# A change to a kernel

A Trainium2 kernel in raw Bass for eight cores. Each change is traced through the code before it is run; then its result is given, and at the end why.

## The inputs

From the reference program:

~~~python
D_MODEL = 1024
BATCH = 1
SEQ = 1024
DEPTH = 1
HEAD_DIM = 64
N_Q_HEADS = 8
N_KV_HEADS = 2
GROUP = N_Q_HEADS // N_KV_HEADS
WINDOW = 128
BLOCK = 128
ATTN_WIDTH = N_Q_HEADS * HEAD_DIM
KV_WIDTH = N_KV_HEADS * HEAD_DIM
CONV_WIDTH_CH = 512
CONV_TAPS = 3
MIX_WIDTH = ATTN_WIDTH + CONV_WIDTH_CH
IN_WIDTH = ATTN_WIDTH + 2 * KV_WIDTH + 3 * CONV_WIDTH_CH
D_FF = 2816
EPS = 1e-6
NEG_INF = -1e30
kernel_name = "hybrid_swa_sink_shortconv_convffn"
_drawn_inputs = setup_inputs
def setup_inputs(seed: int = 0) -> dict:
    key = jax.random.key(seed)
    ks = jax.random.split(key, 16)
    f = jnp.float32
    L = DEPTH
    def gain(k, n):
        return jnp.ones((L, n), f) + 0.05 * jax.random.normal(k, (L, n), f)
    return {
        "x": jax.random.normal(ks[0], (BATCH, SEQ, D_MODEL), f),
        "attn_norm_w": gain(ks[1], D_MODEL),
        "w_in": jax.random.normal(ks[2], (L, D_MODEL, IN_WIDTH), f) * D_MODEL ** -0.5,
        "q_norm_w": gain(ks[3], HEAD_DIM),
        "k_norm_w": gain(ks[4], HEAD_DIM),
        "sinks": 0.5 * jax.random.normal(ks[5], (L, N_Q_HEADS), f),
        "conv_mix_w": jax.random.normal(ks[6], (L, CONV_TAPS, CONV_WIDTH_CH), f) * CONV_TAPS ** -0.5,
        "attn_out_norm_w": gain(ks[7], ATTN_WIDTH),
        "conv_out_norm_w": gain(ks[8], CONV_WIDTH_CH),
        "w_out": jax.random.normal(ks[9], (L, MIX_WIDTH, D_MODEL), f) * MIX_WIDTH ** -0.5,
        "ffn_norm_w": gain(ks[10], D_MODEL),
        "w_up": jax.random.normal(ks[11], (L, D_MODEL, 2 * D_FF), f) * D_MODEL ** -0.5,
        "ffn_conv_w": jax.random.normal(ks[12], (L, CONV_TAPS, 2 * D_FF), f) * CONV_TAPS ** -0.5,
        "w_down": jax.random.normal(ks[13], (L, D_FF, D_MODEL), f) * D_FF ** -0.5,
    }
def setup_inputs(seed=0):
    import zlib
    import numpy as np
    out = dict(_drawn_inputs(seed))
    spreads = {}
    factors = {'sinks': 8.0}
    for name, (base, spread) in spreads.items():
        noise = np.random.default_rng([zlib.crc32(name.encode()), seed]).standard_normal(out[name].shape)
        drawn = base * np.exp(spread * noise) if base else spread * noise
        out[name] = __import__('jax').numpy.asarray(drawn.astype(out[name].dtype))
    for name, factor in factors.items():
        out[name] = (out[name] * factor).astype(out[name].dtype)
    return out
~~~

## The kernel

This version passes the check below.

~~~python
import numpy as np
import concourse.bass as bass
from concourse import mybir
from contextlib import ExitStack
P = 128
CORES = 8
F32 = mybir.dt.float32
F32R = mybir.dt.float32r
ALU = mybir.AluOpType
ACT = mybir.ActivationFunctionType
D = 1024
SEQ = 1024
OWN = SEQ // CORES
HD = 64
NQ = 8
NKV = 2
GROUP = NQ // NKV
WINDOW = 128
CONV = 512
FF = 2816
TAPS = 3
EPS = 1e-6
NEG = -1e30
KT = D // P
NC = CONV // P
NF = FF // P
LOOK = TAPS - 1
FW = OWN + LOOK
CW = OWN + 2 * LOOK
BACK = LOOK + WINDOW - 1
KW = OWN + BACK
F0 = KW - FW
C0 = KW - CW
G_F = 0
G_Q = G_F + KT
G_K = G_Q + 1
G_A = G_K + 1
G_C = G_A + GROUP
T_MIX = G_C + NC
T_FF = T_MIX + NC * TAPS
SINK = T_FF + 2 * NF * TAPS
SINK_H = SINK + NQ
NCOEF = SINK_H + 1
IDENT = 0
MASK = IDENT + P
MASK_H = MASK + 2 * P
NCONST = MASK_H + BACK
TILE_K, TILE_V, TILE_Q, TILE_C = 0, 1, 2, 2 + GROUP
N_IN = TILE_C + 3 * NC
N_OUT = KT
TILE_OUT = N_IN
TILE_UP = TILE_OUT + N_OUT
CHUNK = 2 * KT * P
PAIRS = KT // 2
HEAD_X = 2 * KW
HEAD = HEAD_X + 4 * P
SINGLE = 3
SLOTS = 8
OUT_PARTS = [slice(0, 512), slice(512, 768), slice(768, D)]
LAG = 2
RING = LAG + 2
def chunk_order():
    order = [("tiles", t) for t in range(TILE_Q, TILE_UP, 2)]
    for i in range(NF // 2):
        order += [("tiles", TILE_UP + 4 * i), ("tiles", TILE_UP + 4 * i + 2), ("down", 2 * i)]
    return order
ORDER = chunk_order()
CHUNK_OF = {key: n for n, key in enumerate(ORDER)}
def build(nc):
    first_d = nc.dram_tensor("x_k_v_first", (P, KT + HEAD), F32, kind="ExternalInput").ap()
    head_d = nc.dram_tensor("x_k_v", (PAIRS - 1, P, HEAD), F32, kind="ExternalInput").ap()
    single_d = nc.dram_tensor("single_tiles", (2 * SINGLE, P, KT * P), F32, kind="ExternalInput").ap()
    coef_d = nc.dram_tensor("coef", (P, NCOEF), F32, kind="ExternalInput").ap()
    const_d = nc.dram_tensor("const", (P, NCONST), F32, kind="ExternalInput").ap()
    w_d = nc.dram_tensor("weights", (len(ORDER) - SINGLE, P, CHUNK), F32, kind="ExternalInput").ap()
    out_d = nc.dram_tensor("out_rows", (OWN, D), F32, kind="ExternalOutput").ap()
    with ExitStack() as ctx:
        def sem(name):
            return ctx.enter_context(nc.semaphore(name))
        def sbuf(name, shape, dt=F32):
            return ctx.enter_context(nc.sbuf_tensor(name, shape, dt))
        ring = [sbuf(f"ring{i}", [P, CHUNK]) for i in range(SLOTS)]
        coef = sbuf("coef_sb", [P, NCOEF])
        const = sbuf("const_sb", [P, NCONST])
        ones = sbuf("ones", [P, P])
        head_ones = sbuf("head_ones", [P, P])
        eps = sbuf("eps", [P, 1])
        q_gain = sbuf("q_gain", [P, 1])
        head = sbuf("head", [P, KT + PAIRS * HEAD])
        xg = sbuf("xg", [P, KT, KW])
        xsq = sbuf("xsq", [P, KT, KW])
        x_sum = sbuf("x_sum", [P, KW])
        ln_x = sbuf("ln_x", [P, KW])
        r_x = sbuf("r_x", [P, KW])
        r_xx = sbuf("r_xx", [P, KW])
        k_raw = sbuf("k_raw", [P, KW])
        k_sq = sbuf("k_sq", [P, KW + 1])
        k_sq_hi = sbuf("k_sq_hi", [P, KW + 1], F32R)
        k_sq_lo = sbuf("k_sq_lo", [P, KW + 1], F32R)
        vT = sbuf("vT", [P, KW])
        v_tok = sbuf("v_tok", [P, 3, P])
        q_raw = sbuf("q_raw", [P, GROUP, FW])
        q_sq = sbuf("q_sq", [P, GROUP, FW])
        q_sq_hi = sbuf("q_sq_hi", [P, GROUP, FW], F32R)
        q_sq_lo = sbuf("q_sq_lo", [P, GROUP, FW], F32R)
        head_ones_r = sbuf("head_ones_r", [P, P], F32R)
        ln_k = sbuf("ln_k", [P, KW])
        r_k = sbuf("r_k", [P, KW])
        ln_q = sbuf("ln_q", [P, GROUP, FW])
        r_q = sbuf("r_q", [P, GROUP, FW])
        kn = sbuf("kn", [P, KW])
        qn = sbuf("qn", [P, GROUP, FW])
        qn_h = sbuf("qn_h", [P, P])
        prob = sbuf("prob", [P, NQ, 2 * P])
        probT = sbuf("probT", [P, 4, GROUP * P])
        mx = sbuf("mx", [P, NQ])
        top = sbuf("top", [P, NQ])
        negm = sbuf("negm", [P, NQ])
        sd = sbuf("sd", [P, NQ])
        es = sbuf("es", [P, NQ])
        den = sbuf("den", [P, NQ])
        dsum = sbuf("dsum", [P, NQ])
        rden = sbuf("rden", [P, NQ])
        HR = LOOK * GROUP
        HB = NKV * HR
        prob_h = sbuf("prob_h", [P, BACK])
        probT_h = sbuf("probT_h", [P, LOOK, HB])
        mx_h = sbuf("mx_h", [HB, 1])
        top_h = sbuf("top_h", [HB, 1])
        negm_h = sbuf("negm_h", [HB, 1])
        sd_h = sbuf("sd_h", [HB, 1])
        es_h = sbuf("es_h", [HB, 1])
        den_h = sbuf("den_h", [HB, 1])
        dsum_h = sbuf("dsum_h", [HB, 1])
        rden_h = sbuf("rden_h", [HB, 1])
        aT = sbuf("aT", [P, GROUP, FW])
        a_sq = q_sq
        a_pair = sbuf("a_pair", [P, 2, FW])
        ln_a = sbuf("ln_a", [P, FW])
        r_a = sbuf("r_a", [P, FW])
        c_sb = sbuf("c_sb", [P, 2, CW])
        cu = sbuf("cu", [P, 2, CW])
        cacc = sbuf("cacc", [P, 2, FW])
        y = sbuf("y", [P, NC, FW])
        y_sq = q_raw
        y_sum = sbuf("y_sum", [P, FW])
        ln_c = sbuf("ln_c", [P, FW])
        r_c = sbuf("r_c", [P, FW])
        mix = sbuf("mix", [P, KT, FW])
        x1 = sbuf("x1", [P, KT, FW])
        x1g = xg[:, :, 0:FW]
        x1_sq = xsq[:, :, 0:FW]
        x1_sum = sbuf("x1_sum", [P, FW])
        ln_f = sbuf("ln_f", [P, FW])
        r_f = sbuf("r_f", [P, FW])
        z = sbuf("z", [P, 2, FW])
        acc_g = sbuf("acc_g", [P, 2, OWN])
        acc_u = sbuf("acc_u", [P, 2, OWN])
        silu_g = sbuf("silu_g", [P, 2, OWN])
        gated = sbuf("gated", [P, 2, OWN])
        act_hi = sbuf("act_hi", [P, RING, OWN], F32R)
        act_lo = sbuf("act_lo", [P, RING, OWN], F32R)
        wd_hi = sbuf("wd_hi", [P, RING, D], F32R)
        wd_lo = sbuf("wd_lo", [P, RING, D], F32R)
        def x_pair(i):
            return head[:, KT + i * HEAD:KT + i * HEAD + HEAD_X].rearrange("p (k t) -> p k t", t=KW)
        def x_slice(k):
            return x_pair(k // 2)[:, k % 2, :]
        def kv_weights(tile, k):
            first = KT + k // 2 * HEAD + HEAD_X + (2 * tile + k % 2) * P
            return head[:, first:first + P]
        out_sb = prob[:, :, :].rearrange("p h s -> p (h s)")[:, 0:D]
        ident = const[:, IDENT:IDENT + P]
        bank = [ctx.enter_context(nc.psum_tensor(f"bank{i}", [P, 512], F32)) for i in range(8)]
        SC = bank[3:7]
        MISC = bank[7]
        def proj_bank(n):
            return SC[3] if n == 3 else bank[n if n < 3 else (n - 1) % 3]
        PV = [SC[0], SC[2]]
        OUT_BANK = [3, 4, 7, 0, 1, 2, 3, 4]
        UP = bank[0:5]
        SUM_F = bank[5]
        DOWN = bank[6:8]
        BACK_TURNED = MISC[:, 2 * P:4 * P].rearrange("p (q c) -> p q c", c=P)
        QUAD = 32
        GRID = P // QUAD
        x1_quads = probT[:, :, :].rearrange("p f c -> p (f c)")[:, 0:D].rearrange("p (m t) -> p m t", t=OWN)
        residual = out_sb.rearrange("p (m e) -> p m e", e=P)
        slot_in = [sem(f"slot_in{i}") for i in range(SLOTS)]
        single_in = [sem(f"single_in{n}") for n in range(SINGLE)]
        head_in = [sem(f"head_in{i}") for i in range(PAIRS)]
        coef_in = sem("coef_in")
        const_in = sem("const_in")
        out_stored = sem("out_stored")
        set_up = sem("set_up")
        back_zeroed = sem("back_zeroed")
        ones_set = sem("ones_set")
        q_gain_set = sem("q_gain_set")
        x_gained = sem("x_gained")
        x_squared = sem("x_squared")
        x_added = sem("x_added")
        x_summed = sem("x_summed")
        x_ln = sem("x_ln")
        x_rms = sem("x_rms")
        rxx_out = sem("rxx_out")
        tile_done = sem("tile_done")
        proj_read = sem("proj_read")
        v_turned = sem("v_turned")
        v_out = sem("v_out")
        k_squared = sem("k_squared")
        q_squared = sem("q_squared")
        qk_sq_hi = sem("qk_sq_hi")
        qk_sq_lo = sem("qk_sq_lo")
        head_ones_rounded = sem("head_ones_rounded")
        qk_summed = sem("qk_summed")
        qk_ln = sem("qk_ln")
        qk_rms = sem("qk_rms")
        qk_normed = sem("qk_normed")
        scores_done = sem("scores_done")
        masked = sem("masked")
        shift = sem("shift")
        exps = sem("exps")
        denom = sem("denom")
        divided = sem("divided")
        prob_turned = sem("prob_turned")
        probT_out = sem("probT_out")
        pv_done = [sem(f"pv_done{n}") for n in range(3)]
        attn_out = sem("attn_out")
        attn_squared = sem("attn_squared")
        attn_added = sem("attn_added")
        attn_summed = sem("attn_summed")
        attn_ln = sem("attn_ln")
        attn_rms = sem("attn_rms")
        mix_attn_out = sem("mix_attn_out")
        conv_chain = sem("conv_chain")
        y_squared = sem("y_squared")
        y_added = sem("y_added")
        y_summed = sem("y_summed")
        y_ln = sem("y_ln")
        y_rms = sem("y_rms")
        mix_conv_out = sem("mix_conv_out")
        x1_out = sem("x1_out")
        x1_gained = sem("x1_gained")
        x1_squared = sem("x1_squared")
        x1_added = sem("x1_added")
        x1_summed = sem("x1_summed")
        x1_ln = sem("x1_ln")
        x1_rms = sem("x1_rms")
        z_out = sem("z_out")
        ff_chain = sem("ff_chain")
        silu_out = sem("silu_out")
        gated_out = sem("gated_out")
        act_hi_out = sem("act_hi_out")
        act_lo_out = sem("act_lo_out")
        wd_hi_out = sem("wd_hi_out")
        wd_lo_out = sem("wd_lo_out")
        down_done = sem("down_done")
        out_done = sem("out_done")
        x1_turned = sem("x1_turned")
        residual_in = sem("residual_in")
        out_copied = [sem(f"out_copied{n}") for n in range(len(OUT_PARTS))]
        def col(c):
            return coef[:, c:c + 1]
        def loaded(key):
            n = CHUNK_OF[key]
            return ring[n % SLOTS], slot_in[n % SLOTS], 16 * (n // SLOTS + 1)
        def conv_tile(j, part):
            return TILE_C + 3 * j + part
        block = ctx.enter_context(nc.Block())
        @block.sync
        def _(sp):
            sp.dma_start(head[:, 0:KT + HEAD], first_d).then_inc(head_in[0], 16)
            for i in range(1, PAIRS):
                sp.dma_start(head[:, KT + i * HEAD:KT + (i + 1) * HEAD], head_d[i - 1]).then_inc(head_in[i], 16)
            for n in range(SINGLE):
                sp.dma_start(ring[n][:, 0:KT * P], single_d[2 * n]).then_inc(single_in[n], 16)
                if n == 1:
                    sp.dma_start(const[:, :], const_d).then_inc(const_in, 16)
                sp.dma_start(ring[n][:, KT * P:CHUNK], single_d[2 * n + 1]).then_inc(slot_in[n], 16)
                if n == 0:
                    sp.dma_start(coef[:, :], coef_d).then_inc(coef_in, 16)
            for n in range(SINGLE, len(ORDER)):
                if n >= SLOTS:
                    kind, first = ORDER[n - SLOTS]
                    if kind == "tiles":
                        sp.wait_ge(tile_done, first + 2)
                    else:
                        sp.wait_ge(wd_hi_out, first + 2)
                        sp.wait_ge(wd_lo_out, first + 2)
                sp.dma_start(ring[n % SLOTS][:, :], w_d[n - SINGLE]).then_inc(slot_in[n % SLOTS], 16)
            sp.wait_ge(x1_turned, KT)
            for a in range(GRID):
                for b in range(GRID):
                    sp.dma_start(residual[QUAD * b:QUAD * (b + 1), :, QUAD * a:QUAD * (a + 1)],
                                 x1_quads[QUAD * a:QUAD * (a + 1), :, QUAD * b:QUAD * (b + 1)]).then_inc(residual_in, 16)
            for n in (1, 2):
                sp.wait_ge(out_copied[n], 1)
                sp.dma_start(out_d[:, OUT_PARTS[n]], out_sb[:, OUT_PARTS[n]]).then_inc(out_stored, 16)
            sp.wait_ge(out_stored, 16 * len(OUT_PARTS))
        @block.gpsimd
        def _(pool):
            pool.memset(eps[:, :], EPS)
            pool.memset(head_ones[:, :], 0.0).then_inc(set_up, 1)
            pool.wait_ge(set_up, 1)
            for h in range(2):
                pool.memset(head_ones[HD * h:HD * (h + 1), HD * h:HD * (h + 1)], 1.0).then_inc(set_up, 1)
            pool.wait_ge(set_up, 3)
            pool.memset(k_sq[:, KW:KW + 1], 0.0).then_inc(set_up, 1)
            pool.memset(qn_h[:, :], 0.0).then_inc(back_zeroed, 1)
            pool.memset(prob_h[:, :], 0.0).then_inc(back_zeroed, 1)
            def add_attn_squares(g):
                pool.wait_ge(attn_squared, g + 1)
                pool.tensor_tensor(a_pair[:, g, :], a_sq[:, 2 * g, :], a_sq[:, 2 * g + 1, :], ALU.add).then_inc(attn_added, 1)
            def join_attn_pairs():
                pool.wait_ge(attn_added, 2)
                pool.tensor_tensor(a_pair[:, 0, :], a_pair[:, 0, :], a_pair[:, 1, :], ALU.add).then_inc(attn_added, 1)
            for j in range(1, NC):
                if j == NC - 2:
                    for g in range(2):
                        add_attn_squares(g)
                    join_attn_pairs()
                pool.wait_ge(y_squared, j + 1)
                if j >= 2:
                    pool.wait_ge(y_added, j - 1)
                before = y_sq[:, 0, :] if j == 1 else y_sum[:, :]
                pool.tensor_tensor(y_sum[:, :], before, y_sq[:, j, :], ALU.add).then_inc(y_added, 1)
            for m in range(KT):
                pool.wait_ge(x1_out, m + 1)
                pool.tensor_tensor(x1_sq[:, m, :], x1[:, m, :], x1[:, m, :], ALU.mult).then_inc(x1_squared, 1)
                if m == 0:
                    continue
                pool.wait_ge(x1_squared, m + 1)
                if m >= 2:
                    pool.wait_ge(x1_added, m - 1)
                before = x1_sq[:, 0, :] if m == 1 else x1_sum[:, :]
                pool.tensor_tensor(x1_sum[:, :], before, x1_sq[:, m, :], ALU.add).then_inc(x1_added, 1)
        @block.scalar
        def _(act):
            nc.scalar.preload_act_table_set("natural_log_exp_and_others")
            def rsqrt_ln(dst, total, width, done):
                act.activation(dst, total, ACT.Ln, bias=eps[:, 0:1], scale=1.0 / width).then_inc(done, 1)
            def rsqrt_exp(dst, ln, done):
                act.activation(dst, ln, ACT.Exp, scale=-0.5).then_inc(done, 1)
            for i in range(KT // 2):
                act.wait_ge(head_in[i], 16)
                act.activation(xsq[:, 2 * i:2 * i + 2, :], x_pair(i), ACT.Square).then_inc(x_squared, 1)
            act.wait_ge(set_up, 4)
            act.activation(head_ones_r[:, :], head_ones[:, :], ACT.Copy).then_inc(head_ones_rounded, 1)
            act.wait_ge(x_summed, 1)
            rsqrt_ln(ln_x[:, :], MISC[:, 0:KW], D, x_ln)
            act.wait_ge(x_ln, 1)
            rsqrt_exp(r_x[:, :], ln_x[:, :], x_rms)
            act.wait_ge(proj_read, TILE_K + 1)
            act.activation(k_sq[:, 0:KW], k_raw[:, :], ACT.Square).then_inc(k_squared, 1)
            act.wait_ge(k_squared, 1)
            act.activation(k_sq_hi[:, :], k_sq[:, :], ACT.Copy).then_inc(qk_sq_hi, 1)
            for j in range(GROUP):
                if j == 2:
                    act.wait_ge(v_turned, 1)
                    act.activation(v_tok[:, :, :], MISC[:, 0:3 * P].rearrange("p (s e) -> p s e", e=P),
                                   ACT.Copy).then_inc(v_out, 1)
                act.wait_ge(proj_read, TILE_Q + j + 1)
                act.activation(q_sq[:, j, :], q_raw[:, j, :], ACT.Square).then_inc(q_squared, 1)
                if j % 2 == 1:
                    act.wait_ge(q_squared, j + 1)
                    act.activation(q_sq_hi[:, j - 1:j + 1, :], q_sq[:, j - 1:j + 1, :], ACT.Copy).then_inc(qk_sq_hi, 1)
            act.wait_ge(qk_summed, 1)
            rsqrt_ln(ln_k[:, :], SC[0][:, 0:KW], HD, qk_ln)
            for i in range(2):
                act.wait_ge(qk_summed, i + 2)
                rsqrt_ln(ln_q[:, 2 * i:2 * i + 2, :], SC[i + 1][:, 0:2 * FW].rearrange("p (j t) -> p j t", t=FW), HD, qk_ln)
            act.wait_ge(qk_ln, 1)
            rsqrt_exp(r_k[:, :], ln_k[:, :], qk_rms)
            act.wait_ge(qk_ln, 3)
            rsqrt_exp(r_q[:, :, :], ln_q[:, :, :], qk_rms)
            def probT_copy(f):
                act.wait_ge(prob_turned, f + 1)
                act.activation(probT[:, f, :], SC[f][:, :], ACT.Copy).then_inc(probT_out, 1)
            for g in range(NKV):
                act.wait_ge(shift, 3 * g + 3)
                for h in range(GROUP * g, GROUP * (g + 1)):
                    act.activation(prob[:, h, :], prob[:, h, :], ACT.Exp, bias=negm[:, h:h + 1],
                                   accum_out=den[:, h:h + 1])
                cols = slice(GROUP * g, GROUP * (g + 1))
                act.activation(es[:, cols], sd[:, cols], ACT.Exp).then_inc(exps, 1)
            act.wait_ge(shift, 9)
            act.activation(prob_h[0:HB, :], prob_h[0:HB, :], ACT.Exp, bias=negm_h[:, :], accum_out=den_h[:, :])
            act.activation(es_h[:, :], sd_h[:, :], ACT.Exp).then_inc(exps, 1)
            for j in range(2):
                act.wait_ge(conv_chain, 5 * j + 5)
                act.activation(y_sq[:, j, :], y[:, j, :], ACT.Square).then_inc(y_squared, 1)
            for f in range(4):
                probT_copy(f)
            act.wait_ge(prob_turned, 5)
            act.activation(probT_h[:, :, :], BACK_TURNED[:, :, 0:HB], ACT.Copy).then_inc(probT_out, 1)
            def attn_copy(g):
                act.wait_ge(pv_done[g], 1)
                act.activation(aT[:, 2 * g:2 * g + 2, LOOK:FW], PV[g][:, 0:2 * P].rearrange("p (j t) -> p j t", t=OWN),
                               ACT.Copy).then_inc(attn_out, 1)
            def attn_square(g):
                act.wait_ge(attn_out, g + 2)
                act.activation(a_sq[:, 2 * g:2 * g + 2, :], aT[:, 2 * g:2 * g + 2, :], ACT.Square).then_inc(attn_squared, 1)
            attn_copy(0)
            act.wait_ge(pv_done[2], 1)
            act.activation(aT[:, :, 0:LOOK], MISC[:, 0:HR].rearrange("p (q j) -> p j q", j=GROUP),
                           ACT.Copy).then_inc(attn_out, 1)
            attn_square(0)
            attn_copy(1)
            attn_square(1)
            act.wait_ge(conv_chain, 5 * 2 + 5)
            act.activation(y_sq[:, 2, :], y[:, 2, :], ACT.Square).then_inc(y_squared, 1)
            act.wait_ge(attn_summed, 1)
            rsqrt_ln(ln_a[:, :], SC[1][:, 0:FW], NQ * HD, attn_ln)
            act.wait_ge(attn_ln, 1)
            rsqrt_exp(r_a[:, :], ln_a[:, :], attn_rms)
            act.wait_ge(conv_chain, 5 * NC)
            act.activation(y_sq[:, NC - 1, :], y[:, NC - 1, :], ACT.Square).then_inc(y_squared, 1)
            act.wait_ge(y_summed, 1)
            rsqrt_ln(ln_c[:, :], SC[3][:, 0:FW], CONV, y_ln)
            act.wait_ge(y_ln, 1)
            rsqrt_exp(r_c[:, :], ln_c[:, :], y_rms)
            for m in range(KT):
                act.wait_ge(x1_out, m + 1)
                act.activation(x1g[:, m, :], x1[:, m, :], ACT.Copy, scale=col(G_F + m)).then_inc(x1_gained, 1)
            act.wait_ge(x1_summed, 1)
            rsqrt_ln(ln_f[:, :], SUM_F[:, 0:FW], D, x1_ln)
            act.wait_ge(x1_ln, 1)
            rsqrt_exp(r_f[:, :], ln_f[:, :], x1_rms)
            def round_down(f):
                src, came, value = loaded(("down", f - f % 2))
                act.wait_ge(came, value)
                if f >= RING:
                    act.wait_ge(down_done, f - RING + 1)
                act.activation(wd_hi[:, f % RING, :], src[:, (f % 2) * D:(f % 2 + 1) * D],
                               ACT.Copy).then_inc(wd_hi_out, 1)
            round_down(0)
            for f in range(NF):
                if f < NF - 1:
                    round_down(f + 1)
                act.wait_ge(ff_chain, 6 * f + 3)
                if f >= 2:
                    act.wait_ge(gated_out, f - 1)
                act.activation(silu_g[:, f % 2, :], acc_g[:, f % 2, :], ACT.Silu).then_inc(silu_out, 1)
                act.wait_ge(gated_out, f + 1)
                act.activation(act_hi[:, f % RING, :], gated[:, f % 2, :], ACT.Copy).then_inc(act_hi_out, 1)
            act.wait_ge(out_copied[0], 1)
            act.dma_start(out_d[:, OUT_PARTS[0]], out_sb[:, OUT_PARTS[0]]).then_inc(out_stored, 16)
        @block.tensor
        def _(pe):
            def product(out, key, t, rhs, first=0, last=KT, before=None):
                w, came, value = loaded(key)
                n = CHUNK_OF[key]
                if n < SINGLE and t == 0:
                    pe.wait_ge(single_in[n], 16)
                else:
                    pe.wait_ge(came, value)
                for k in range(first, last):
                    if before:
                        before(k)
                    mm = pe.matmul(out, w[:, (t * KT + k) * P:(t * KT + k + 1) * P], rhs(k),
                                   start=k == 0, stop=k == KT - 1)
                return mm
            def project(n, between=None):
                start = F0 if TILE_Q <= n < TILE_C or (n >= TILE_C and (n - TILE_C) % 3 == 2) else \
                    C0 if n >= TILE_C else 0
                if n >= 4:
                    pe.wait_ge(proj_read, n - 2 if n >= 7 else n - 3)
                product(proj_bank(n)[:, 0:KW - start], ("tiles", n - n % 2), n % 2,
                        lambda k: xg[:, k, start:KW], before=between).then_inc(tile_done, 1)
            def project_kv(i):
                pe.wait_ge(head_in[i], 16)
                for tile in (TILE_K, TILE_V):
                    for k in (2 * i, 2 * i + 1):
                        if tile == TILE_K:
                            pe.wait_ge(x_gained, k + 1)
                        mm = pe.matmul(proj_bank(tile)[:, 0:KW], kv_weights(tile, k), xg[:, k, :],
                                       start=k == 0, stop=k == KT - 1)
                    if i == PAIRS - 1:
                        mm.then_inc(tile_done, 1)
            def turn(g):
                pe.wait_ge(divided, g + 1)
                for s in range(2):
                    for i in range(4):
                        mm = pe.transpose(SC[2 * g + s][:, i * P:(i + 1) * P],
                                          prob[:, 4 * g + i, s * P:(s + 1) * P], ident)
                    mm.then_inc(prob_turned, 1)
            def attend(g):
                pe.wait_ge(probT_out, 2 * g + 2)
                for s in range(2):
                    for kv in range(NKV):
                        rows = slice(HD * kv, HD * (kv + 1))
                        mm = pe.matmul(PV[g][rows, 0:2 * P], v_tok[:, 1 + s, rows],
                                       probT[:, 2 * g + s, 2 * kv * P:2 * (kv + 1) * P], start=s == 0, stop=s == 1)
                mm.then_inc(pv_done[g], 1)
            pe.wait_ge(ones_set, 1)
            for _ in range(10):
                pe.matmul(proj_bank(2)[:, 0:P], ones[:, :], ones[:, :], start=True, stop=True)
            for i in range(PAIRS):
                project_kv(i)
            def sum_squares(k):
                if k == 2:
                    pe.wait_ge(x_added, KT // 2)
                    pe.matmul(MISC[:, 0:KW], ones[:, :], x_sum[:, :], start=True, stop=True).then_inc(x_summed, 1)
            project(TILE_Q, sum_squares)
            for j in (1, 2):
                project(TILE_Q + j)
            pe.wait_ge(const_in, 16)
            pe.wait_ge(proj_read, TILE_V + 1)
            for s, first in enumerate((0, 1, 1 + P)):
                mm = pe.transpose(MISC[:, s * P:(s + 1) * P], vT[:, first:first + P], ident)
            mm.then_inc(v_turned, 1)
            project(TILE_Q + 3)
            project(conv_tile(0, 0))
            pe.wait_ge(head_ones_rounded, 1)
            pe.wait_ge(qk_sq_hi, 1)
            pe.wait_ge(qk_sq_lo, 1)
            for i, part in enumerate((k_sq_hi, k_sq_lo)):
                mm = pe.matmul(SC[0][:, 0:KW + 1], head_ones_r[:, :], part[:, :], start=i == 0, stop=i == 1)
            mm.then_inc(qk_summed, 1)
            def sum_q_pair(p):
                pe.wait_ge(qk_sq_hi, p + 2)
                pe.wait_ge(qk_sq_lo, p + 2)
                for i, part in enumerate((q_sq_hi, q_sq_lo)):
                    mm = pe.matmul(SC[p + 1][:, 0:2 * FW], head_ones_r[:, :],
                                   part[:, 2 * p:2 * p + 2, :].rearrange("p j t -> p (j t)"), start=i == 0, stop=i == 1)
                mm.then_inc(qk_summed, 1)
            def sum_last_pair(k):
                if k == 2:
                    sum_q_pair(1)
            sum_q_pair(0)
            project(conv_tile(0, 1), sum_last_pair)
            project(conv_tile(0, 2))
            pe.wait_ge(qk_normed, 2)
            for g in range(2):
                for i in range(2):
                    for kv in range(NKV):
                        rows = slice(HD * kv, HD * (kv + 1))
                        mm = pe.matmul(SC[2 * g + kv][:, i * 2 * P:(i + 1) * 2 * P], qn[rows, 2 * g + i, LOOK:FW],
                                       kn[rows, 1:KW], start=True, stop=True)
                mm.then_inc(scores_done, 1)
            def score_back(k):
                if k == 2:
                    pe.wait_ge(qk_normed, 4)
                    pe.matmul(MISC[:, 0:BACK], qn_h[:, :], kn[:, 0:BACK], start=True, stop=True).then_inc(scores_done, 1)
            project(conv_tile(1, 0), score_back)
            for part in (1, 2):
                project(conv_tile(1, part))
            project(conv_tile(2, 0))
            turn(0)
            project(conv_tile(2, 1))
            turn(1)
            attend(0)
            pe.wait_ge(divided, 3)
            for q in range(LOOK):
                mm = pe.transpose(BACK_TURNED[:, q, :], prob_h[:, q:q + P], ident)
            mm.then_inc(prob_turned, 1)
            project(conv_tile(2, 2))
            pe.wait_ge(probT_out, 5)
            for kv in range(NKV):
                rows = slice(HD * kv, HD * (kv + 1))
                for q in range(LOOK):
                    mm = pe.matmul(MISC[rows, GROUP * q:GROUP * (q + 1)], v_tok[:, q, rows],
                                   probT_h[:, q, HR * kv + GROUP * q:HR * kv + GROUP * (q + 1)], start=True, stop=True)
            mm.then_inc(pv_done[2], 1)
            attend(1)
            project(conv_tile(3, 0))
            pe.wait_ge(attn_added, 3)
            pe.matmul(SC[1][:, 0:FW], ones[:, :], a_pair[:, 0, :], start=True, stop=True).then_inc(attn_summed, 1)
            project(conv_tile(3, 1))
            project(conv_tile(3, 2))
            def mixer(m, first, last):
                return product(bank[OUT_BANK[m]][:, 0:FW], ("tiles", TILE_OUT + m - m % 2), m % 2,
                               lambda k: mix[:, k, :], first, last)
            AHEAD = 6
            for m in range(AHEAD):
                if m == 0:
                    pe.wait_ge(mix_attn_out, GROUP)
                if m == 3:
                    pe.wait_ge(y_added, NC - 1)
                    pe.matmul(SC[3][:, 0:FW], ones[:, :], y_sum[:, :], start=True, stop=True).then_inc(y_summed, 1)
                    pe.wait_ge(proj_read, N_IN)
                mixer(m, 0, GROUP)
            pe.wait_ge(mix_conv_out, NC)
            for m in range(AHEAD):
                mixer(m, GROUP, KT).then_inc(tile_done, 1)
            for m in range(AHEAD, KT):
                pe.wait_ge(x1_out, m - AHEAD + 1)
                mixer(m, 0, KT).then_inc(tile_done, 1)
            def up(n):
                if n >= len(UP):
                    pe.wait_ge(z_out, n - len(UP) + 1)
                def gained(k):
                    if n == 0:
                        pe.wait_ge(x1_gained, k + 1 if k < KT - 1 else KT)
                if n == 0:
                    pe.wait_ge(x1_out, AHEAD)
                product(UP[n % len(UP)][:, 0:FW], ("tiles", TILE_UP + n - n % 2), n % 2, lambda k: x1g[:, k, :],
                        before=gained).then_inc(tile_done, 1)
            def down(f, halves=(0, 1)):
                pe.wait_ge(act_lo_out, f + 1)
                pe.wait_ge(wd_lo_out, f + 1)
                r = f % RING
                for n in halves:
                    cols = slice(n * 512, (n + 1) * 512)
                    for i, (a, w) in enumerate(((act_hi, wd_hi), (act_hi, wd_lo), (act_lo, wd_hi))):
                        mm = pe.matmul(DOWN[n][:, :], a[:, r, :], w[:, r, cols], start=f == 0 and i == 0,
                                       stop=f == NF - 1 and i == 2)
                    if f == NF - 1:
                        mm.then_inc(out_done, 1)
                    elif n == 1:
                        mm.then_inc(down_done, 1)
            for f in range(NF):
                up(2 * f)
                if f == 0:
                    pe.wait_ge(x1_added, KT - 1)
                    pe.matmul(SUM_F[:, 0:FW], ones[:, :], x1_sum[:, :], start=True, stop=True).then_inc(x1_summed, 1)
                up(2 * f + 1)
                if f >= LAG:
                    down(f - LAG)
            for f in range(NF - LAG, NF):
                down(f)
        @block.vector
        def _(dve):
            dve.memset(ones[:, :], 1.0).then_inc(ones_set, 1)
            def add_x_squares(i):
                dve.wait_ge(x_squared, i + 1)
                if i >= 2:
                    dve.wait_ge(x_added, i - 1)
                dve.tensor_tensor(xsq[:, 0:2, :], xsq[:, 0:2, :], xsq[:, 2 * i:2 * i + 2, :], ALU.add).then_inc(x_added, 1)
            for i in range(KT // 2):
                dve.wait_ge(head_in[i], 16)
                for k in (2 * i, 2 * i + 1):
                    dve.tensor_scalar(xg[:, k, :], x_slice(k), head[:, k:k + 1], None, ALU.mult).then_inc(x_gained, 1)
                if i >= 1:
                    add_x_squares(i)
            dve.wait_ge(x_added, KT // 2 - 1)
            dve.tensor_tensor(x_sum[:, :], xsq[:, 0, :], xsq[:, 1, :], ALU.add).then_inc(x_added, 1)
            dve.wait_ge(coef_in, 16)
            dve.tensor_scalar(q_gain[:, :], col(G_Q), float(HD) ** -0.5, None, ALU.mult).then_inc(q_gain_set, 1)
            dve.wait_ge(x_rms, 1)
            dve.tensor_tensor(r_xx[:, :], r_x[:, :], r_x[:, :], ALU.mult).then_inc(rxx_out, 1)
            def take(n, dst, factor):
                dve.wait_ge(tile_done, n + 1)
                src = proj_bank(n)[:, 0:factor.free_size()]
                dve.tensor_tensor(dst, src, factor, ALU.mult).then_inc(proj_read, 1)
            def take_c(j):
                if j == 0:
                    dve.wait_ge(rxx_out, 1)
                take(conv_tile(j, 0), c_sb[:, j % 2, :], r_xx[:, C0:KW])
            def take_u(j):
                dve.wait_ge(proj_read, conv_tile(j, 0) + 1)
                take(conv_tile(j, 1), cu[:, j % 2, :], c_sb[:, j % 2, :])
            def convolve(j):
                taps = [col(T_MIX + TAPS * j + i) for i in range(TAPS)]
                acc, src = cacc[:, j % 2, :], cu[:, j % 2, :]
                dve.wait_ge(proj_read, conv_tile(j, 1) + 1)
                dve.tensor_scalar(acc, src[:, 2:2 + FW], taps[2], None, ALU.mult).then_inc(conv_chain, 1)
                for i in (1, 0):
                    dve.wait_ge(conv_chain, 5 * j + 2 - i)
                    dve.scalar_tensor_tensor(acc, src[:, i:i + FW], taps[i], acc, ALU.mult, ALU.add).then_inc(conv_chain, 1)
                dve.wait_ge(conv_chain, 5 * j + 3)
                dve.tensor_tensor(acc, acc, r_x[:, F0:KW], ALU.mult).then_inc(conv_chain, 1)
            def take_b(j):
                n = conv_tile(j, 2)
                dve.wait_ge(tile_done, n + 1)
                dve.wait_ge(conv_chain, 5 * j + 4)
                dve.tensor_tensor(y[:, j, :], proj_bank(n)[:, 0:FW], cacc[:, j % 2, :], ALU.mult).then_inc(conv_chain, 1)
                dve.wait_ge(conv_chain, 5 * j + 5)
                dve.sem_inc(proj_read, 1)
            def shifts(n, m_, t_, nm_, s_, sink):
                dve.wait_ge(masked, n + 1)
                dve.tensor_tensor(t_, m_, sink, ALU.max).then_inc(shift, 1)
                dve.wait_ge(shift, 3 * n + 1)
                dve.tensor_scalar(nm_, t_, -1.0, None, ALU.mult).then_inc(shift, 1)
                dve.tensor_tensor(s_, sink, t_, ALU.subtract).then_inc(shift, 1)
            def mask_max(g):
                dve.wait_ge(scores_done, g + 1)
                for h in range(GROUP * g, GROUP * (g + 1)):
                    mm = dve.tensor_tensor_reduce(out=prob[:, h, :], in0=SC[h // 2][:, (h % 2) * 2 * P:(h % 2 + 1) * 2 * P],
                                                  in1=const[:, MASK:MASK + 2 * P], scale=1.0, scalar=-3e38,
                                                  op0=ALU.add, op1=ALU.max, accum_out=mx[:, h:h + 1])
                mm.then_inc(masked, 1)
                cols = slice(GROUP * g, GROUP * (g + 1))
                shifts(g, mx[:, cols], top[:, cols], negm[:, cols], sd[:, cols],
                       coef[:, SINK + GROUP * g:SINK + GROUP * (g + 1)])
            def mask_max_h():
                dve.wait_ge(scores_done, 3)
                dve.wait_ge(back_zeroed, 2)
                dve.tensor_tensor_reduce(out=prob_h[0:HB, :], in0=MISC[0:HB, 0:BACK], in1=const[0:HB, MASK_H:MASK_H + BACK],
                                         scale=1.0, scalar=-3e38, op0=ALU.add, op1=ALU.max,
                                         accum_out=mx_h[:, :]).then_inc(masked, 1)
                shifts(2, mx_h[:, :], top_h[:, :], negm_h[:, :], sd_h[:, :], coef[0:HB, SINK_H:SINK_H + 1])
            def reciprocals(n, d_, e_, s_, r_):
                dve.wait_ge(exps, n + 1)
                dve.tensor_tensor(s_, d_, e_, ALU.add).then_inc(denom, 1)
                dve.wait_ge(denom, 2 * n + 1)
                dve.reciprocal(r_, s_).then_inc(denom, 1)
                dve.wait_ge(denom, 2 * n + 2)
            def divide(g):
                cols = slice(GROUP * g, GROUP * (g + 1))
                reciprocals(g, den[:, cols], es[:, cols], dsum[:, cols], rden[:, cols])
                for h in range(GROUP * g, GROUP * (g + 1)):
                    mm = dve.tensor_scalar(prob[:, h, :], prob[:, h, :], rden[:, h:h + 1], None, ALU.mult)
                mm.then_inc(divided, 1)
            def divide_h():
                reciprocals(2, den_h[:, :], es_h[:, :], dsum_h[:, :], rden_h[:, :])
                dve.tensor_scalar(prob_h[0:HB, :], prob_h[0:HB, :], rden_h[:, :], None, ALU.mult).then_inc(divided, 1)
            def q_rest(p):
                pair = slice(2 * p, 2 * p + 2)
                dve.wait_ge(qk_sq_hi, p + 2)
                dve.tensor_tensor(q_sq_lo[:, pair, :], q_sq[:, pair, :], q_sq_hi[:, pair, :].bitcast(F32),
                                  ALU.subtract).then_inc(qk_sq_lo, 1)
            take(TILE_K, k_raw[:, :], r_x[:, :])
            take(TILE_V, vT[:, :], r_x[:, :])
            dve.wait_ge(qk_sq_hi, 1)
            dve.tensor_tensor(k_sq_lo[:, :], k_sq[:, :], k_sq_hi[:, :].bitcast(F32), ALU.subtract).then_inc(qk_sq_lo, 1)
            for j in range(GROUP):
                take(TILE_Q + j, q_raw[:, j, :], r_x[:, F0:KW])
                if j == 2:
                    q_rest(0)
            q_rest(1)
            take_c(0)
            take_u(0)
            dve.wait_ge(qk_rms, 1)
            dve.scalar_tensor_tensor(kn[:, :], k_raw[:, :], col(G_K), r_k[:, :], ALU.mult, ALU.mult).then_inc(qk_normed, 1)
            dve.wait_ge(qk_rms, 2)
            dve.wait_ge(q_gain_set, 1)
            flat = lambda t: t[:, :, :].rearrange("p j t -> p (j t)")
            dve.scalar_tensor_tensor(flat(qn), flat(q_raw), q_gain[:, 0:1], flat(r_q),
                                     ALU.mult, ALU.mult).then_inc(qk_normed, 1)
            dve.wait_ge(back_zeroed, 1)
            for kv in range(NKV):
                rows = slice(HD * kv, HD * (kv + 1))
                dve.scalar_tensor_tensor(qn_h[rows, HR * kv:HR * (kv + 1)].rearrange("p (q j) -> p j q", j=GROUP),
                                         q_raw[rows, :, 0:LOOK], q_gain[rows, 0:1], r_q[rows, :, 0:LOOK],
                                         ALU.mult, ALU.mult).then_inc(qk_normed, 1)
            convolve(0)
            take_b(0)
            dve.wait_ge(const_in, 16)
            for g in range(NKV):
                mask_max(g)
            mask_max_h()
            take_c(1)
            take_u(1)
            divide(0)
            convolve(1)
            take_b(1)
            divide(1)
            divide_h()
            for j in range(2, NC):
                take_c(j)
                if j == NC - 1:
                    dve.wait_ge(attn_rms, 1)
                    for i in range(GROUP):
                        dve.scalar_tensor_tensor(mix[:, i, :], aT[:, i, :], col(G_A + i), r_a[:, :],
                                                 ALU.mult, ALU.mult).then_inc(mix_attn_out, 1)
                take_u(j)
                convolve(j)
                take_b(j)
            dve.wait_ge(y_rms, 1)
            for i in range(NC):
                dve.scalar_tensor_tensor(mix[:, GROUP + i, :], y[:, i, :], col(G_C + i), r_c[:, :],
                                         ALU.mult, ALU.mult).then_inc(mix_conv_out, 1)
            for m in range(KT):
                dve.wait_ge(tile_done, TILE_OUT + m + 1)
                dve.tensor_tensor(x1[:, m, :], bank[OUT_BANK[m]][:, 0:FW], x_slice(m)[:, F0:KW], ALU.add).then_inc(x1_out, 1)
            def ff_convolve(n):
                f, s = n // 2, n % 2
                zt, acc = z[:, s, :], (acc_g, acc_u)[s][:, f % 2, :]
                taps = [col(T_FF + TAPS * (f + s * NF) + i) for i in range(TAPS)]
                dve.wait_ge(tile_done, TILE_UP + n + 1)
                dve.tensor_tensor(zt, UP[n % len(UP)][:, 0:FW], r_f[:, :], ALU.mult).then_inc(z_out, 1)
                dve.wait_ge(z_out, n + 1)
                dve.tensor_scalar(acc, zt[:, 2:2 + OWN], taps[2], None, ALU.mult).then_inc(ff_chain, 1)
                for i in (1, 0):
                    dve.wait_ge(ff_chain, 3 * n + 2 - i)
                    dve.scalar_tensor_tensor(acc, zt[:, i:i + OWN], taps[i], acc, ALU.mult, ALU.add).then_inc(ff_chain, 1)
            dve.wait_ge(x1_rms, 1)
            def down_rest(f):
                src, _, _ = loaded(("down", f - f % 2))
                dve.wait_ge(wd_hi_out, f + 1)
                dve.tensor_tensor(wd_lo[:, f % RING, :], src[:, (f % 2) * D:(f % 2 + 1) * D],
                                  wd_hi[:, f % RING, :].bitcast(F32), ALU.subtract).then_inc(wd_lo_out, 1)
            down_rest(0)
            def turn_x1(m):
                dve.wait_ge(x1_out, m + 1)
                dve.transpose(x1_quads[:, m, :], x1[:, m, LOOK:FW]).then_inc(x1_turned, 1)
            for f in range(NF):
                ff_convolve(2 * f)
                ff_convolve(2 * f + 1)
                dve.wait_ge(silu_out, f + 1)
                dve.wait_ge(ff_chain, 6 * f + 6)
                dve.tensor_tensor(gated[:, f % 2, :], silu_g[:, f % 2, :], acc_u[:, f % 2, :], ALU.mult).then_inc(gated_out, 1)
                if f < NF - 1:
                    down_rest(f + 1)
                dve.wait_ge(act_hi_out, f + 1)
                dve.tensor_tensor(act_lo[:, f % RING, :], gated[:, f % 2, :], act_hi[:, f % RING, :].bitcast(F32),
                                  ALU.subtract).then_inc(act_lo_out, 1)
                if 2 <= f < KT + 2:
                    turn_x1(f - 2)
            dve.wait_ge(residual_in, 16 * GRID * GRID)
            for n, part in enumerate(OUT_PARTS):
                half = part.start // 512
                dve.wait_ge(out_done, half + 1)
                dve.tensor_tensor(out_sb[:, part], DOWN[half][:, part.start - 512 * half:part.stop - 512 * half],
                                  out_sb[:, part], ALU.add).then_inc(out_copied[n], 1)
def weight_chunks(w_in, w_out, w_up, w_down):
    attn = NQ * HD
    heads = lambda j: [h * HD + d for h in (j, GROUP + j) for d in range(HD)]
    width = NKV * HD
    cols = [list(range(attn, attn + width)), list(range(attn + width, attn + 2 * width))]
    cols += [heads(j) for j in range(GROUP)]
    base = attn + 2 * width
    for j in range(NC):
        for part in (1, 2, 0):
            first = base + part * CONV + j * P
            cols.append(list(range(first, first + P)))
    tiles = [w_in[:, c] for c in cols]
    rows = [r for j in range(GROUP) for r in heads(j)] + list(range(attn, attn + CONV))
    w_out = w_out[rows]
    tiles += [w_out[:, m * P:(m + 1) * P] for m in range(KT)]
    for f in range(NF):
        tiles += [w_up[:, s * FF + f * P:s * FF + (f + 1) * P] for s in range(2)]
    parts = lambda tile: tile.reshape(KT, P, P).transpose(1, 0, 2)
    kv = np.stack([parts(tiles[TILE_K]), parts(tiles[TILE_V])])
    single = np.stack([parts(tiles[t]).reshape(P, KT * P) for t in range(TILE_Q, TILE_Q + 2 * SINGLE)])
    chunks = np.empty((len(ORDER), P, CHUNK), np.float32)
    for n, (kind, first) in enumerate(ORDER):
        if kind == "tiles":
            pair = np.stack(tiles[first:first + 2])
            chunks[n] = pair.reshape(2, KT, P, P).transpose(2, 0, 1, 3).reshape(P, CHUNK)
        else:
            pair = w_down[first * P:(first + 2) * P]
            chunks[n] = pair.reshape(2, P, D).transpose(1, 0, 2).reshape(P, CHUNK)
    return kv, single, chunks[SINGLE:]
def constants(core):
    table = np.zeros((P, NCONST), np.float32)
    table[:, IDENT:IDENT + P] = np.eye(P, dtype=np.float32)
    q, s = np.arange(P)[:, None], np.arange(2 * P)[None, :]
    rel = q + P - s
    seen = (rel >= 0) & (rel < WINDOW) & (core * OWN + s - P >= 0)
    table[:, MASK:MASK + 2 * P] = np.where(seen, 0.0, NEG)
    for r in range(NKV * LOOK * GROUP):
        rel = (r // GROUP % LOOK - LOOK) - (np.arange(BACK) - BACK)
        seen = (rel >= 0) & (rel < WINDOW) & (core * OWN + np.arange(BACK) - BACK >= 0)
        table[r, MASK_H:MASK_H + BACK] = np.where(seen, 0.0, NEG)
    return table
def coefficients(ffn_norm_w, q_norm_w, k_norm_w, attn_out_norm_w, conv_out_norm_w,
                 conv_mix_w, ffn_conv_w, sinks):
    table = np.zeros((P, NCOEF), np.float32)
    table[:, G_F:G_F + KT] = ffn_norm_w.reshape(KT, P).T
    table[:, G_Q] = np.tile(q_norm_w, 2)
    table[:, G_K] = np.tile(k_norm_w, 2)
    table[:, G_A:G_A + GROUP] = attn_out_norm_w.reshape(NKV, GROUP, HD).transpose(0, 2, 1).reshape(P, GROUP)
    table[:, G_C:G_C + NC] = conv_out_norm_w.reshape(NC, P).T
    table[:, T_MIX:T_MIX + NC * TAPS] = conv_mix_w.reshape(TAPS, NC, P).transpose(2, 1, 0).reshape(P, NC * TAPS)
    table[:, T_FF:T_FF + 2 * NF * TAPS] = ffn_conv_w.reshape(TAPS, 2 * NF, P).transpose(2, 1, 0).reshape(P, -1)
    order = [GROUP * kv + 2 * g + i for g in range(2) for kv in range(NKV) for i in range(2)]
    table[:, SINK:SINK + NQ] = np.broadcast_to(sinks[order], (P, NQ))
    for r in range(NKV * LOOK * GROUP):
        table[r, SINK_H] = sinks[GROUP * (r // (LOOK * GROUP)) + r % GROUP]
    return table
def kernel(x, attn_norm_w, w_in, q_norm_w, k_norm_w, sinks, conv_mix_w, attn_out_norm_w,
           conv_out_norm_w, w_out, ffn_norm_w, w_up, ffn_conv_w, w_down):
    import concourse.bacc as bacc
    from concourse.bass_utils import run_bass_kernel_spmd
    take = lambda a: np.asarray(a)[0]
    kv, single, chunks = weight_chunks(take(w_in), take(w_out), take(w_up), take(w_down))
    gain = take(attn_norm_w).reshape(KT, P).T
    coef = coefficients(take(ffn_norm_w), take(q_norm_w), take(k_norm_w),
                        take(attn_out_norm_w), take(conv_out_norm_w), take(conv_mix_w), take(ffn_conv_w), take(sinks))
    padded = np.concatenate([np.zeros((BACK, D), np.float32), take(x)])
    in_maps = []
    for core in range(CORES):
        rows = padded[core * OWN:core * OWN + KW]
        cols = rows.T.reshape(KT, P, KW)
        pairs = [np.concatenate([cols[2 * i], cols[2 * i + 1]] + [kv[t, :, k] for t in range(2) for k in (2 * i, 2 * i + 1)],
                                axis=1) for i in range(PAIRS)]
        in_maps.append({"x_k_v_first": np.concatenate([gain, pairs[0]], axis=1), "x_k_v": np.stack(pairs[1:]),
                        "single_tiles": single, "coef": coef, "const": constants(core), "weights": chunks})
    nc = bacc.Bacc("TRN2", target_bir_lowering=False, num_devices=1)
    build(nc)
    r = run_bass_kernel_spmd(nc, in_maps, core_ids=list(range(CORES)))
    return np.concatenate([r.results[core]["out_rows"] for core in range(CORES)])[None]
~~~

## The check

Each version is built for the chip and then run in the instruction-level simulator with its race detector on. The run must end, and the outputs must be finite and agree with the reference within bounds. A version can fail by a data race, a semaphore race, a deadlock, NaN or inf, wrong values, a read of memory that it has not written, or a refusal by the build. The simulator fills memory that was never written with NaN and refuses most reads of bytes that still belong to an earlier tile. The race detector takes semaphore waits and drains, with what follows from them, as order. Queue order serves between TensorE's matmuls and transposes, except in the row-tile case below; on another engine it does not order a compute instruction's write after an earlier compute instruction's read, whatever the distance. It also counts as data races, when nothing orders them, two engines on one PSUM bank and 32-partition quadrant, reads included; two matmuls from different row tiles of one tiling mode into one bank and quadrant; and two Pool instructions in which different Q7 cores both read or both write the same 16 partitions, the cores being counted from each operand's start partition. A wait on an engine's compute instruction covers its earlier compute instructions. Most reads of SBUF or PSUM bytes last written under another tensor's name are refused, padding included.

## Change 1, to the kernel above

~~~diff
--- before.py
+++ after.py
@@ -493,7 +493,8 @@
                                        probT[:, 2 * g + s, 2 * kv * P:2 * (kv + 1) * P], start=s == 0, stop=s == 1)
                 mm.then_inc(pv_done[g], 1)
             pe.wait_ge(ones_set, 1)
-            for _ in range(10):
+            pe.wait_ge(head_in[0], 1)
+            for _ in range(5):
                 pe.matmul(proj_bank(2)[:, 0:P], ones[:, :], ones[:, :], start=True, stop=True)
             for i in range(PAIRS):
                 project_kv(i)
~~~

### Trace

1. The diff has one hunk, in the tensor block. After `pe.wait_ge(ones_set, 1)` it inserts `pe.wait_ge(head_in[0], 1)`. It then cuts the warm-up loop from `range(10)` to `range(5)`. It touches semaphores `ones_set` and `head_in[0]`, buffer `ones`, and `proj_bank(2)[:, 0:P]`, which is `bank[2]` columns 0 to 127. No shape, DMA or increment changes.

2. Can the new wait be met at all? The incrementer is `sp.dma_start(head[:, 0:KT + HEAD], first_d).then_inc(head_in[0], 16)`, the first instruction on the sync queue, with no wait before it. It depends on nothing from TensorE. The count goes from 0 to 16, so a threshold of 1 is reached and no cycle forms.

3. Does a threshold of 1 expose unlanded bytes? The Trainium skill's page on DMA says that only the full 16 means that all data landed, and that intermediate values say nothing about which bytes have. The five matmuls behind the wait read `ones[:, :]` twice and nothing of `head`. `ones` is written by `dve.memset(ones[:, :], 1.0).then_inc(ones_set, 1)`, and `pe.wait_ge(ones_set, 1)` still stands before the loop. The partial count therefore guards no data.

4. Could the early wait make a later reader rely on it? The first reader of `head` on TensorE is in `project_kv(0)`, which opens with `pe.wait_ge(head_in[i], 16)` for i = 0. That is the full count. For i = 1, 2, 3 the same line waits 16 on `head_in[1]`, `head_in[2]` and `head_in[3]`, which are separate semaphores. `xg` reads for k = 0 and 1 wait `x_gained` at 1 and 2, and for the last pair at 7 and 8. ScalarE and VectorE each keep their own `wait_ge(head_in[i], 16)`.

5. Can different increments meet the wait at 1? `head_in[0]` belongs to one DMA in the whole kernel: the loop after it runs `range(1, PAIRS)` and uses `head_in[i]`. No other instruction increments it, and none clears it. Two transfers in flight do not share it. On the chip one of up to 16 engines supplies the first unit, or the sequencer does for k below 16, but each unit comes from this same DMA. With 128 partitions outermost k is 16. If a detector treated those units as separate increments, it could object to a value of 1. The printed check does not say that it splits one DMA's increment, so a residual doubt stays here.

6. Is a wait value that is not a multiple of 16 illegal? The skill's table advises waiting for multiples of 16, with the danger being unlanded data. Step 3 shows nothing is consumed behind this wait. The stated rule of the language side is on the increment, which remains 16. Whether a builder refuses the value 1 is not shown.

7. Does the shorter warm-up lose an initialisation? Each trip writes the same 128 columns of `bank[2]` with `start=True, stop=True`. Trips 1, 3 and 5 are identical, so trips 6 to 10 added no byte. The later user is `project(TILE_Q, ...)`, where n = 2 gives `bank[2]`, start F0 = 127 and width KW - F0 = 257 - 127 = 130. Its k = 0 matmul has `start=True`, which overwrites all 130 columns including 128 and 129. Nothing reads the warm-up product.

8. Does the bank see a second engine meanwhile? VectorE reads `bank[2]` only through `take(TILE_Q, ...)`, after `tile_done` reaches 3. TensorE reaches that increment after the warm-up in its own queue, and its matmuls complete in program order. K and V use banks 0 and 1. The order between the warm-up and the projection is TensorE on TensorE with a full 128-row tile, which queue order covers.

9. Does any semaphore count depend on the trip number? The loop matmuls carry no `then_inc`, so `tile_done` still reads 1 and 2 after K and V. The following `project` calls see the same values.

10. No fault is certain. Values are unchanged, since only discarded products were removed. The riskiest new access is the wait at 1 on a DMA semaphore; `pe.wait_ge(head_in[i], 16)` in `project_kv` closes its data side, and the single incrementer closes its semaphore side. The forecast is a pass, with the remaining risk being a semaphore complaint about the partial count.

Verdict before the run: it passes the check (chance of passing: 77 in 100).

### Result

The version failed with a semaphore race.

~~~text
SemaphoreRace: PE (I-526) waits for semaphore $111 head_in0 >= 1, which can be met part-way through SP (I-52) (incremented it to 16): on hardware the wait may pass before all of it has landed.
~~~

## Trying a fix

The message puts the wait on PE (I-526): `head_in0 >= 1` is the inserted `pe.wait_ge(head_in[0], 1)`. SP (I-52) is the DMA that fills `head[:, 0:KT + HEAD]` and raises the same semaphore to 16. It is the only incrementer, but its 16 units do not arrive as one event, so 1 can be met while up to 15 are outstanding. Step 5 left this as a doubt and took the single incrementer as enough; the wait is refused although the matmuls behind it read only `ones`. The repair has to wait for a completed DMA, so the threshold becomes 16, which holds the warm-up to the first load and keeps five trips. The other printed DMA waits use 16 or multiples of 16 that cover whole transfers and need no change.

~~~diff
--- before.py
+++ after.py
@@ -494,5 +494,5 @@
                 mm.then_inc(pv_done[g], 1)
             pe.wait_ge(ones_set, 1)
-            pe.wait_ge(head_in[0], 1)
+            pe.wait_ge(head_in[0], 16)
             for _ in range(5):
                 pe.matmul(proj_bank(2)[:, 0:P], ones[:, :], ones[:, :], start=True, stop=True)
~~~

At 16 no part of the first load is outstanding, so the partial count is gone. The same value is already awaited by `project_kv(0)`, and the DMA has no wait before it, so no deadlock can form. The five matmuls still read the set `ones` and carry no increment; `bank[2]` is overwritten by the Q projection. A second fault hidden by the first is the small remaining risk, and a pass is expected. Chance of passing: 97 in 100.

The patched version passed the check.

The run confirms that the full count clears the race with five trips kept; the patched version was not run on a chip. The patch cures the reported fault but gives up starting the warm-up at the first partial arrival. "The repair has to wait for a completed DMA" is too strong: the warm-up reads only `ones`, so removing the added line would also remove the partial wait, at the price of the gate.

## Why change 1 failed

The rule that decides comes from the message: a threshold that falls inside one DMA's increment is a semaphore race if the wait may pass before all of it has landed, whatever is read behind the wait. The Trainium skill's page on DMA gives the reason: up to 16 SDMA engines each post a +1 as their own data lands. Before the change the warm-up waited only for `pe.wait_ge(ones_set, 1)`, and `project_kv` took the full count.

On a chip the early pass would do no harm by the printed code. The matmuls behind it read only `ones`, and every reader of `head` sits behind a wait for 16. Here only the checker objects; a chip run of this version is not run.

The trace in hindsight. Step 5 went wrong. It saw that "each unit comes from this same DMA" and that a detector "could object to a value of 1", then set this aside because "the printed check does not say that it splits one DMA's increment". Step 6 had the rule in hand, "waiting for multiples of 16", and took its only danger to be unlanded data, so step 3's correct finding that nothing is consumed behind the wait was used to excuse the threshold. Step 10 repeated that.

The code showed it before the run: `then_inc(head_in[0], 16)` against a wait of 1, while every other DMA wait printed uses 16 or a multiple of it, as in `pe.wait_ge(single_in[n], 16)`. The conclusions of steps 7 to 9 on the shorter loop hold, and the patched version passed with its five trips. Step 8 is too narrow in saying that VectorE reads `bank[2]` "only through `take(TILE_Q, ...)`": later input tiles such as n = 6 (`proj_bank` gives `bank[(n - 1) % 3]`), `OUT_BANK[5]` and `UP[2]` are read there too, but all of them come after the warm-up and behind `tile_done` waits.

To carry over. When a change adds or lowers a wait on a DMA's semaphore, compare the threshold with that DMA's full increment: a value that falls part-way through it, on an engine that nothing has yet ordered after the whole increment, is reported as a semaphore race even if nothing behind the wait reads the transferred bytes.
